# A change to a kernel

A Trainium2 kernel in raw Bass. Each change is traced through the code before it is run; then its result is given, and at the end why.

## The inputs

From the reference program:

~~~python
D_MODEL = 1024
BATCH = 1
SEQ = 512
DEPTH = 2
CHUNK = 64
N_MIXERS = 2
EPS = 1e-6
MLA_HEADS = 8
QK_NOPE = 128
QK_ROPE = 64
V_HEAD = 128
Q_LORA = 384
KV_LORA = 256
ROPE_THETA = 10000.0
Q_BLOCK = 128
SSM_WIDTH = D_MODEL
SSM_GROUP = 16
SSM_GROUPS = SSM_WIDTH // SSM_GROUP
SSM_STATE = 64
DT_MIN = 1e-3
DT_MAX = 1e-1
D_FF = 2816
CONV_W = 3
N_MLA_LAYERS = (DEPTH + 1) // 2
N_SSM_LAYERS = DEPTH // 2
kernel_name = "hybrid_mla_s5_convffn_stream_encoder"
~~~

The reference program's inputs, by name, type and shape:

~~~text
x: float32 [1, 512, 1024]
positions: int32 [1, 512]
mla_w_a: float32 [1, 1024, 704]
mla_g_q: float32 [1, 384]
mla_g_kv: float32 [1, 256]
mla_w_uq: float32 [1, 384, 1536]
mla_w_ukv: float32 [1, 256, 2048]
mla_w_o: float32 [1, 1024, 1024]
ssm_w_in: float32 [1, 1024, 1024]
ssm_lambda_re: float32 [1, 64, 64]
ssm_lambda_im: float32 [1, 64, 64]
ssm_log_dt: float32 [1, 64]
ssm_b_re: float32 [1, 64, 64, 16]
ssm_b_im: float32 [1, 64, 64, 16]
ssm_c_re: float32 [1, 64, 16, 64]
ssm_c_im: float32 [1, 64, 16, 64]
ssm_d: float32 [1, 1024]
ssm_w_glu: float32 [1, 1024, 2048]
ffn_w_up: float32 [2, 1024, 5632]
ffn_conv_w: float32 [2, 3, 5632]
ffn_conv_b: float32 [2, 5632]
ffn_w_down: float32 [2, 2816, 1024]
g_mix: float32 [2, 1024]
g_ffn: float32 [2, 1024]
g_final: float32 [1024]
~~~

## The kernel

This version passes the check below. Parts that the changes do not touch are left out, as marked.

~~~python
from contextlib import ExitStack
import numpy as np
import concourse.bass as bass
from concourse import mybir
P = 128
D, S, DEPTH = 1024, 512, 2
KD = D // P
TT = S // P
EPS = 1e-6
CHUNK = 64
HEADS, NOPE, ROPE, VH = 8, 128, 64, 128
Q_LORA, KV_LORA = 384, 256
KQ, KKV = Q_LORA // P, KV_LORA // P
SCALE = float(NOPE + ROPE) ** -0.5
THETA = 10000.0
# ... lines 16 to 18 left out
G, PS, C = 64, 64, 16
# ... lines 20 to 27 left out
TWO_PI = 2.0 * np.pi
MAGIC = 12582912.0
PI_1 = 6.28125
PI_2 = float(np.float32(1.9350051879882812e-03))
# ... lines 32 to 37 left out
F32 = mybir.dt.float32
# ... lines 39 to 51 left out
for _n, _c, _u in PHASES:
    FIRST[_n] = _b
    _b += _c
    PHASE_OF += [_n] * _c
NBLOCKS = _b
NWA, NUNIT_BLOCKS = 6, 10
def nth(b):
    return b + 1 if b < NWA else b + 1 - NUNIT_BLOCKS
WA_READ = {0: 1, 1: 2, 5: 3, 2: 4, 3: 5, 4: 6}
QUNITS = [("r", 0), ("n", 0), ("n", 1), ("r", 1), ("n", 2), ("n", 3), ("r", 2), ("n", 4), ("n", 5), ("r", 3), ("n", 6),
# ... lines 62 to 68 stand in the diff
    return QUNITS[u - 2 * HEADS]
UNIT_READ = {}
_count = {"kq": 0, "v": 0, "r": 0}
for _u in range(NUNITS):
    _k = {"k": "kq", "n": "kq", "v": "v", "r": "r"}[unit_kind(_u)[0]]
    _count[_k] += 1
    UNIT_READ[_u] = (_k, _count[_k])
UNIT_END = {FIRST["ukv"]: 7, FIRST["ukv"] + 1: 8, FIRST["ukv"] + 2: 15, FIRST["ukv"] + 3: 16}
UNIT_END.update({FIRST["uq"] + _c: 2 * HEADS + 2 * _c + 2 for _c in range(6)})
def _bank(b):
# ... lines 79 to 94 left out
def bank_free(b):
    return max([WA_READ.get(c, nth(c)) for c in range(b) if BANK[c] == BANK[b]], default=0)
# ... lines 97 to 108 left out
WIDTH = {"q": Q_LORA, "kv": KV_LORA}
# ... lines 110 to 136 left out
def build(nc, d):
    ctx = ExitStack()
    with ctx:
        base = [(nc.sbuf_base + 63) // 64 * 64]
        def place(name, shape, dt, at):
            size = 4 * int(np.prod(shape[1:]))
# ... lines 143 to 145 left out
        def keep(name, shape, dt=F32):
            t, base[0] = place(name, shape, dt, base[0])
            return t
        def sem(name):
            return ctx.enter_context(nc.semaphore(name))
        X = keep("X", [P, KD, S])
        g_at = base[0]
        GH = keep("GH", [P, KD, S], FR)
        GL = keep("GL", [P, KD, S], FR)
        ah_at = base[0]
        AH = keep("AH", [P, KD, S], FR)
        al_at = base[0]
        AL = keep("AL", [P, KD, S], FR)
        RAW = [keep(f"RAW{i}", [P, 8 * P]) for i in range(RW)]
        WH = [keep(f"WH{i}", [P, 8 * P], FR) for i in range(RH)]
        WL = [keep(f"WL{i}", [P, 8 * P], FR) for i in range(RH)]
        stat_at = base[0]
        RSTD = keep("RSTD", [P, S])
        SS = keep("SS", [P, S])
# ... lines 165 to 171 stand in the diff
        STD = keep("STD", [P, TT])
        RCOL = keep("RCOL", [P, TT])
        RX = keep("RX", [P, TT])
        MSQ = keep("MSQ", [P, TT])
        EPST = keep("EPST", [P, 1])
        INV = keep("INV", [P, 1])
        MX = keep("MX", [P, 32])
        SM = keep("SM", [P, 32])
        RS = keep("RS", [P, 32])
        DCOL = keep("DCOL", [P, KD])
        MASK = keep("MASK", [P, C])
        small = {n: keep("s_" + n, [P, NQ]) for n in
# ... lines 184 to 196 left out
        KR2[0], at = place("KR2E", [P, S], FR, at)
        KR2[1], at = place("KR2O", [P, S], FR, at)
        PR_ = [None] * TT
        PR_[TT - 1], attn_end = place("P3", [P, S], F32, at)
        PT = [None, None]
        PT[1], _ = place("PT1", [P, TT, S], F32, stat_at)
        CT = [None, None]
        for i in range(2):
            CT[i], _ = place(f"CT{i}", [P, S], F32, q_at + 2048 * (6 + i))
        FB, _ = place("FB", [P, S], F32, q_at + 2048 * 5)
# ... lines 207 to 212 stand in the diff
        KANG, at = place("KANG", [P, P], F32, at)
        TRIG = [None, None]
        TRIG[0], at = place("COSQ", [P, P], F32, at)
        TRIG[1], at = place("SINQ", [P, P], F32, at)
        WARM, _ = place("WARM", [P, S], F32, at)
        ET, at = place("ET", [P, NJ, 2, QJ, P], F32, A0)
        WC, at = place("WC", [P, NQ, NK], F32, at)
        WS, at = place("WS", [P, NQ, NK], F32, at)
        f0 = at
        Z, CV = [None, None], [None, None]
# ... lines 223 to 275 left out
        bank = [ctx.enter_context(nc.psum_tensor(f"bank{i}", [P, S], F32)) for i in range(8)]
# ... lines 277 to 280 left out
        s_raw = [sem(f"raw{i}_loaded") for i in range(RW)]
        s_hi, s_lo, s_mm, s_ev = sem("w_hi"), sem("w_lo"), sem("block_done"), sem("bank_read")
        s_rawh, s_hih, s_loh = [sem("raw0_half"), sem("raw1_half")], sem("w_hi_half"), sem("w_lo_half")
        s_thi, s_act = sem("tile_hi"), sem("tile_lo")
        s_sq, s_ss = sem("squared"), sem("sq_summed")
        s_st, s_std, s_dg, s_bc, s_rstd = sem("stat"), sem("std"), sem("diag"), sem("bcast"), sem("rstd")
        s_x = [sem(f"x{k}_loaded") for k in range(KD)]
        s_par, s_tab, s_pos, s_const = sem("gain_loaded"), sem("tables_loaded"), sem("pos_loaded"), sem("const_made")
        s_sml, s_ang, s_trig = sem("lambda_loaded"), sem("angles"), sem("trig")
        s_ra, s_cs, s_sel, s_csc = sem("rotary_angles"), sem("rotary_trig"), sem("trig_spread"), sem("trig_copied")
        s_tv, s_fb, s_un, s_uh = sem("latent_squares"), sem("factor_copied"), sem("unit_done"), sem("unit_hi")
# ... lines 292 to 298 stand in the diff
        s_spar, s_pw, s_wk, s_wcs = sem("s5_loaded"), sem("powers"), sem("turn_powers"), sem("turns")
        s_O, s_G, s_bbk, s_et, s_etc = sem("O"), sem("G"), sem("BBK"), sem("ET"), sem("ET_copied")
        s_kp, s_k0, s_kt, s_kw, s_ow = sem("KP"), sem("K0"), sem("KT"), sem("kd_written"), sem("od_written")
        s_tmr, s_or = [sem(f"TM{j}_loaded") for j in range(NJ)], [sem(f"O{j}_loaded") for j in range(NJ)]
        s_uw, s_ur = sem("ud_written"), [sem(f"U{i}_loaded") for i in range(3)]
        s_rt, s_E, s_X, s_Y, s_g = sem("RT"), sem("E"), sem("states"), sem("Y"), sem("gelu")
        s_yw, s_yr = sem("yd_written"), [sem("YB0_loaded"), sem("YB1_loaded")]
        s_sig = sem("sigmoid")
        s_fin, s_out = sem("final"), sem("out_written")
        s_lh, s_xh, s_sqh, s_ssh, s_mh, s_sdh, s_rch, s_bch, s_xg = (sem(n) for n in (
# ... lines 309 to 326 left out
        def _(sp):
# ... lines 328 to 341 left out
            sp.dma_start(GAIN[:], d["gain"]).then_inc(s_par, 16)
            x_in(1)
            load_half(1, 0)
            x_in(2)
            x_in(3)
            load_half(0, 1)
            load_half(1, 1)
            for k in range(4, KD):
                x_in(k)
            load(2)
# ... lines 352 to 358 stand in the diff
            sp.dma_start(INV[:], d["inv"]).then_inc(s_pos, 16)
            for t, n in ((CRE, "cre"), (CIN, "cim"), (MASK, "mask")):
                sp.dma_start(t[:], d[n]).then_inc(s_spar, 16)
            def spill(j):
                sp.wait_ge(s_O, j + 1)
                sp.dma_start(OD[j], OO[j % 2][:].rearrange("p r q c s -> p r (q c s)")).then_inc(s_ow, 16)
            def lags(j):
                sp.wait_ge(s_kt, j + 1)
                sp.dma_start(KD_[j], KT[:]).then_inc(s_kw, 16)
            for b in range(4, FIRST["win"] + 4):
# ... lines 369 to 379 left out
            def u_out(j):
                sp.wait_ge(s_ev, nth(FIRST["win"] + j))
# ... lines 382 to 433 left out
        def _(act):
            act_ = nc.scalar.activation
            def hi(b):
# ... lines 437 to 444 left out
                act_(WH[b % RH][:, :n], RAW[b % RW][:, :n], ACT.Copy).then_inc(s_hi, 1)
            def std(norm):
# ... lines 447 to 449 left out
                act_(STD[:], MSQ[:] if norm in ("kv", "q") else bank[2][:, 0:TT], ACT.Sqrt, bias=EPST[:, 0:1],
                     scale=1.0 / WIDTH.get(norm, D)).then_inc(s_std, 1)
            def square(src, dst, key, j):
                act_(dst[:], src, ACT.Square).then_inc(s_sq, 1)
            sm = small
            def x_hi(k):
                act.wait_ge(s_x[k], 16)
                act_(GH[:, k, :], X[:, k, :], ACT.Identity, scale=gain("mix0", k)).then_inc(s_thi, 1)
            def x_square(k):
                if k >= 2:
                    act.wait_ge(s_ss, k - 1)
                square(X[:, k, :], SQ[k % 2], "x", k)
            def latent_square(b, j, used):
                act.wait_ge(s_mm, nth(b))
                act.wait_ge(s_ss, used)
                square(bank[BANK[b]][:], SQ[j], "c", b)
            def latent_hi(b, j):
                act.wait_ge(s_ev, WA_READ[b])
                act_(AH[:, b, :], CT[j][:], ACT.Copy).then_inc(s_thi, 1)
            def factor(norm, dst):
                act.wait_ge(s_bc, NORMS.index(norm) + 1)
# ... lines 471 to 477 stand in the diff
            hi_half(0, 0)
            act.wait_ge(s_par, 16)
            for k in range(KD):
                x_hi(k)
                if k == 1:
                    hi_half(1, 0)
                if k == 3:
                    hi_half(0, 1)
                    hi_half(1, 1)
            for k in range(2):
# ... lines 488 to 522 left out
            def unit_hi(u):
                kind, i = unit_kind(u)
                act.wait_ge(s_un, u + 1)
                src = bank[UNIT_BANK[u]][:]
                if kind == "k":
                    act_(KH[:, i, :], src, ACT.Copy).then_inc(s_uh, 1)
                elif kind == "n":
                    act_(QH[:, i, :], src, ACT.Copy).then_inc(s_uh, 1)
                elif kind == "v":
                    b, t = i // TT, i % TT
                    act_(V[:, t, 512 * b:512 * b + 512], src, ACT.Copy).then_inc(s_read["v"], 1)
                else:
# ... lines 535 to 540 stand in the diff
            def rope_hi(r):
                act.wait_ge(s_rq, r + 2)
                t = RAWR[(r + 1) % 3]
                act_(QRS[0:64, 2 * r, :], t[0:64, :], ACT.Copy)
                act_(QRS[64:128, 2 * r + 1, :], t[64:128, :], ACT.Copy).then_inc(s_rh, 1)
            unit_hi(0)
# ... lines 547 to 552 stand in the diff
            latent_hi(3, 1)
            unit_hi(5)
            unit_hi(6)
            hi(9)
            unit_hi(7)
            latent_hi(4, 0)
            hi(10)
            unit_hi(8)
            spread(0, COS)
            unit_hi(9)
            unit_hi(10)
            spread(1, SIN)
            unit_hi(11)
            unit_hi(12)
            unit_hi(13)
            key_rope_hi()
            unit_hi(14)
            hi(11)
            unit_hi(15)
            hi(12)
            for r in range(3):
# ... lines 574 to 579 stand in the diff
                        rope_hi(r - 1)
            def exps(n):
                qb = n % 4
                N = (qb + 1) * P
                act.wait_ge(s_mx, n + 1)
                if n >= 4:
                    act.wait_ge(s_pt, n - 3)
                act_(PR_[qb][:, :N], bank[2 + n % 3][:, :N], ACT.Exp, bias=MX[:, n:n + 1],
                     accum_out=SM[:, n:n + 1]).then_inc(s_p, 1)
            def pt_copy(n):
                h, qb = n // 4, n % 4
                act.wait_ge(s_pt, n + 1)
                if h >= 2:
                    act.wait_ge(s_pv, h - 1)
                act_(PT[h % 2][:, 0:qb + 1, qb * P:(qb + 1) * P],
                     bank[5 + n % 3][:, 0:(qb + 1) * P].rearrange("p (a b) -> p a b", a=qb + 1),
                     ACT.Copy).then_inc(s_ptc, 1)
            def o_hi(h):
# ... lines 598 to 603 stand in the diff
                if n >= 4:
                    pt_copy(n - 4)
                if n < 4 * HEADS:
                    exps(n)
                if n in (0, 1):
                    unit_hi(26 + n)
                if n == 12:
                    rope_hi(3)
                if n == 2:
                    act.wait_ge(s_spar, 16 * 3)
                    act_(CIN[:], CIN[:], ACT.Copy, scale=-1.0).then_inc(s_neg, 1)
                if n == 20:
                    hi(FIRST["uq"] + 5 + RH)
                if 11 <= n < 4 * HEADS and n % 4 == 3:
                    o_hi((n - 11) // 4)
# ... lines 619 to 625 stand in the diff
                    act_(GH[:, j, :], X[:, j, :], ACT.Identity, scale=gain(kind, j)).then_inc(s_thi, 1)
                square(X[:, j, :], SQ[j % 2], key, j)
                if kind == "final":
                    act_(X[:, j, :], X[:, j, :], ACT.Identity, scale=gain(kind, j)).then_inc(s_xg, 1)
            for j, b in enumerate(span("wo")):
                act.wait_ge(s_mm, nth(b))
                if j < KD - 1:
                    hi(b + RH)
                next_tile("n_wo", "ffn0", j, b)
            hi(FIRST["up00"] + RH - 1)
            def block_rows(j):
                if j >= 1:
                    act.wait_ge(s_et, j)
                for r, t in enumerate((BBR, BBI)):
                    for gi in range(2):
                        rows = slice(64 * gi, 64 * gi + 64)
                        m = act_(BBK[rows, r, :, C * gi:C * gi + C], t[rows, QJ * j:QJ * j + QJ, :], ACT.Copy)
                m.then_inc(s_bbk, 1)
            def matrices_out(j):
                act.wait_ge(s_et, j + 1)
                for r in range(2):
                    act_(ET[:, j, r, :, :], bank[4 + r][:].rearrange("p (q m) -> p q m", q=QJ), ACT.Copy)
                if j >= 1:
                    act.wait_ge(s_kt, j)
                act_(KP[:, :, LQ:], bank[6][:, 0:P].rearrange("p (c s) -> p c s", s=LQ)[:, :, 0:LQ - 1],
                     ACT.Copy).then_inc(s_etc, 1)
            def lags_out(j):
# ... lines 653 to 658 left out
                act_(KT[:].rearrange("p t (c s) -> p t c s", s=LQ), lags, ACT.Copy).then_inc(s_kt, 1)
# ... lines 660 to 666 left out
            def ffn(l, done):
# ... lines 668 to 672 left out
                for t, (f0_, n) in enumerate(THIRDS):
# ... lines 674 to 677 left out
                    def hid(i):
                        act.wait_ge(s_h, h0 + i + 1)
                        act_(AH[:, i, :], HH[:], ACT.Copy).then_inc(s_thi, 1)
                    for i in range(n):
                        for p in range(2):
# ... lines 683 to 688 left out
                            act.wait_ge(s_ev, nth(b))
                            if p == 0 and i > 0:
                                act.wait_ge(s_h, h0 + i)
                            act_(CV[p][:], Z[p][:, 2:S + 2], ACT.Identity, scale=CONV[:, c, 2:3],
                                 bias=CONV[:, c, 3:4]).then_inc(s_c, 1)
# ... lines 694 to 710 left out
            def final_squares(h):
                for i, j in enumerate(LAST3):
                    act.wait_ge(s_xh, 3 * h + i + 1)
                    if j < KD - 1:
                        act.wait_ge(s_ss, SQ0["n_dn12"] + j - 1)
                    else:
                        act.wait_ge(s_ssh, 2 * h + 1)
                    act_(SQ[j % 2][:, HALF[h]], X[:, j, HALF[h]], ACT.Square).then_inc(s_sqh, 1)
                    if j < KD - 1:
                        act_(X[:, j, HALF[h]], X[:, j, HALF[h]], ACT.Identity, scale=gain("final", j)).then_inc(s_xg, 1)
            def final_std(h):
                act.wait_ge(s_mh, h + 1)
                act_(STD[:, 2 * h:2 * h + 2], bank[2 + 2 * h][:, 0:2], ACT.Sqrt, bias=EPST[:, 0:1],
                     scale=1.0 / D).then_inc(s_sdh, 1)
            ffn(0, ("n_wo", "n_dn02", "mix1"))
            std("n_dn02")
            def decay(j):
# ... lines 728 to 731 left out
                act_(RT[j % 2][:, :, 1:], small["r8"][:, QJ * j:QJ * j + QJ].unsqueeze(2).broadcast_to(
                    [P, QJ, NK - 1]), ACT.Copy).then_inc(s_rt, 1)
# ... lines 734 to 741 left out
            def y_tile(j):
                act.wait_ge(s_yr[j % 2], 16 * (j // 2 + 1))
                act_(AH[:, j, :].rearrange("p (k s) -> p s k", s=LQ), YB[j % 2][:], ACT.Copy).then_inc(s_thi, 1)
# ... lines 745 to 756 left out
            for i in range(KD):
# ... lines 758 to 761 left out
                if i > 0:
                    act.wait_ge(s_ev, nth(b - 2))
# ... lines 764 to 771 left out
        def _(dve):
# ... lines 773 to 780 left out
            def add_square(key, j, ss=None, first=False):
# ... lines 782 to 784 left out
                if first:
                    v.tensor_copy(ss[:], SQ[j % 2][:]).then_inc(s_ss, 1)
                else:
                    dve.wait_ge(s_ss, n)
                    v.tensor_tensor(ss[:], ss[:], SQ[j % 2][:], ALU.add).then_inc(s_ss, 1)
            def rstd_cols(norm, col):
# ... lines 791 to 797 left out
                for t in range(TT):
                    m = v.tensor_scalar(DIAG[:, t, :], IDENT[:], col[:, t:t + 1], None, ALU.mult)
                m.then_inc(s_dg, 1)
            def rstd_copy(norm, dst):
                dve.wait_ge(s_bc, NORMS.index(norm) + 1)
                v.tensor_copy(dst[:], bank[3][:]).then_inc(s_rstd, 1)
                v.drain()
            def rstd(norm, dst, col):
                dve.wait_ge(s_std, NORMS.index(norm) + 1)
                v.reciprocal(col[:], STD[:]).then_inc(s_dg, 1)
# ... lines 808 to 813 stand in the diff
            def rotary_angles(dst, cosine):
                v.tensor_scalar(KANG[:], POSF[:], 1.0 / TWO_PI, 0.25 if cosine else 0.0, ALU.mult, ALU.add)
                v.drain()
                v.tensor_scalar(KANG[:], KANG[:], MAGIC, MAGIC, ALU.add, ALU.subtract)
                v.drain()
                src = POSF
                for part in (PI_1, PI_2, PI_3):
                    v.scalar_tensor_tensor(out=dst[:], in0=KANG[:], scalar=-part, in1=src[:], op0=ALU.mult, op1=ALU.add)
                    v.drain()
                    src = dst
                if cosine:
                    v.tensor_scalar(dst[:], dst[:], np.pi / 2, None, ALU.add)
                    v.drain()
                v.tensor_scalar(dst[:], dst[:], PI_IN, -PI_IN, ALU.min, ALU.max).then_inc(s_ra, 1)
# ... lines 828 to 852 left out
            def latent(b, j, factor):
# ... lines 854 to 857 left out
                v.scalar_tensor_tensor(out=CT[j][:], in0=bank[BANK[b]][:], scalar=g, in1=FB[:],
                                       op0=ALU.mult, op1=ALU.mult).then_inc(s_ev, 1)
            def latent_lo(b, j):
                dve.wait_ge(s_thi, TILE0["c"] + b + 1)
                v.tensor_tensor(AL[:, b, :], CT[j][:], AH[:, b, :].bitcast(F32), ALU.subtract).then_inc(s_act, 1)
            def mean_square(norm):
                c0 = TT * NORMS.index(norm)
                dve.wait_ge(s_st, NORMS.index(norm) + 1)
                v.tensor_tensor(MSQ[:], bank[2][:, c0:c0 + TT], RX[:], ALU.mult)
                v.drain()
# ... lines 868 to 874 stand in the diff
            v.tensor_copy(POSF[:], POSI[:])
            v.drain()
            v.tensor_scalar(POSF[:], POSF[:], INV[:, 0:1], None, ALU.mult)
            v.drain()
            lo(5)
            mean_square("kv")
            add_square("c", KKV, first=True)
            rstd_cols("kv", RCOL)
            rotary_angles(TRIG[0], True)
            lo(6)
# ... lines 885 to 891 left out
            dve.wait_ge(s_ss, KD + 4)
            v.tensor_tensor(SS[:], SS[:], SQ[0][:], ALU.add).then_inc(s_ss, 1)
            rotary_angles(TRIG[1], False)
            mean_square("q")
            rstd_cols("q", RCOL)
            lo(8)
            dve.wait_ge(s_ang, 4)
            v.reciprocal(small["rden"][:], small["t3"][:]).then_inc(s_den, 1)
            def unit_lo(u):
                kind, i = unit_kind(u)
                hi_, lo_ = (KH, KL) if kind == "k" else (QH, QL)
                dve.wait_ge(s_uh, UNIT_READ[u][1])
# ... lines 904 to 914 stand in the diff
                    m = v.tensor_tensor(KR2[i][rows, :], RAWR[0][rows, :], KR1[rows, :].bitcast(F32), ALU.subtract)
                m.then_inc(s_qr, 1)
            def rope_lo(r):
                t = RAWR[(r + 1) % 3]
                dve.wait_ge(s_rh, r + 2)
                for i, (rows, other) in enumerate(((slice(0, 64), slice(64, 128)), (slice(64, 128), slice(0, 64)))):
                    m = v.tensor_tensor(QRS[other, 2 * r + i, :], t[rows, :], QRS[rows, 2 * r + i, :].bitcast(F32),
                                        ALU.subtract)
                m.then_inc(s_qr, 1)
            dve.wait_ge(s_mm, nth(5))
            dve.wait_ge(s_fb, 1)
            v.tensor_tensor(RAWR[0][:], bank[BANK[5]][:], RSTD[:], ALU.mult).then_inc(s_ev, 1)
# ... lines 927 to 940 left out
            dve.wait_ge(s_csc, 2)
# ... lines 942 to 1006 left out
            def add_x(b, j):
                v.tensor_tensor(X[:, j, :], bank[BANK[b]][:], X[:, j, :], ALU.add).then_inc(s_ev, 1)
            def matrix_op(i):
# ... lines 1010 to 1029 left out
                elif o == 2:
# ... lines 1031 to 1034 left out
                    v.tensor_tensor(OO[j % 2][:, 0], TA[:], TB[:], ALU.add)
# ... lines 1036 to 1055 left out
                else:
                    v.drain()
                    v.tensor_tensor(GM[:, 1], TA[:], TB[:], ALU.add).then_inc(s_G, 1)
            def input_matrix(real):
# ... lines 1060 to 1067 left out
                m = v.tensor_tensor((BBR if real else BBI)[:], ta, tb, ALU.subtract if real else ALU.add)
                if not real:
                    m.then_inc(s_bb, 1)
            def turn_op(i):
# ... lines 1072 to 1083 left out
                m = v.tensor_tensor((WC if o == 0 else WS)[:, sl, n + 1:2 * n], ta, tb, ALU.subtract if o == 0 else ALU.add)
                if i == 2 * len(TURN_PIECES) - 1:
                    m.then_inc(s_wcs, 1)
            def lag0(j):
# ... lines 1088 to 1090 left out
                v.scalar_tensor_tensor(out=KP[:, :, LQ - 1], in0=MASK[:], scalar=DCOL[:, j:j + 1],
                                       in1=bank[2][:, 0:C], op0=ALU.mult, op1=ALU.add).then_inc(s_k0, 1)
# ... lines 1093 to 1109 left out
            def ffn(l, done):
                rstd(done[0], RSTD, RCOL)
                for t, (f0_, n) in enumerate(THIRDS):
# ... lines 1113 to 1120 left out
                    for i in range(n):
                        for p in range(2):
# ... lines 1123 to 1125 left out
                            v.tensor_tensor(Z[p][:, 2:S + 2], bank[BANK[b]][:], RSTD[:], ALU.mult).then_inc(s_ev, 1)
# ... lines 1127 to 1132 left out
                            v.scalar_tensor_tensor(out=CV[p][:], in0=Z[p][:, 1:S + 1], scalar=CONV[:, c, 1:2],
                                                   in1=CV[p][:], op0=ALU.mult, op1=ALU.add)
                            v.drain()
                            m = v.scalar_tensor_tensor(out=CV[p][:], in0=Z[p][:, 0:S], scalar=CONV[:, c, 0:1],
                                                       in1=CV[p][:], op0=ALU.mult, op1=ALU.add)
# ... lines 1138 to 1161 left out
            def final_add(j, h):
                dve.wait_ge(s_lh, 3 * h + j - (KD - 3) + 1)
                v.tensor_tensor(X[:, j, HALF[h]], bank[LAST[j, h]][:, HALF[h]], X[:, j, HALF[h]], ALU.add).then_inc(s_xh, 1)
            def final_sum(j, h):
                dve.wait_ge(s_sqh, 3 * h + j - (KD - 3) + 1)
                dve.wait_ge(s_ss, SQ0["n_dn12"] + KD - 3)
                if j > KD - 3:
                    dve.wait_ge(s_ssh, 2 * h + 1)
                v.tensor_tensor(SS[:, HALF[h]], SS[:, HALF[h]], SQ[j % 2][:, HALF[h]], ALU.add).then_inc(s_ssh, 1)
# ... lines 1171 to 1192 left out
            def u_out(j):
# ... lines 1194 to 1197 left out
                v.tensor_tensor(UB[j % 2][:], bank[BANK[b]][:].rearrange("p (k s) -> p s k", s=LQ),
                                RSTD[:].rearrange("p (k s) -> p s k", s=LQ), ALU.mult).then_inc(s_ev, 1)
                lo(b + RH)
            def states(j):
# ... lines 1202 to 1216 left out
                v.tensor_tensor(SE[:, 0], SA[:, 0], SB[:, 1], ALU.add)
# ... lines 1218 to 1220 left out
                for r in range(2):
                    v.tensor_tensor_scan(SA[:, r], rt, SE[:, r], 0.0, ALU.mult, ALU.add)
# ... lines 1223 to 1229 left out
                v.tensor_tensor(XI[p][:, :, 1:], SB[:, 0].rearrange(q, k=NK), SE[:, 1].rearrange(q, k=NK),
                                ALU.add).then_inc(s_X, 1)
# ... lines 1232 to 1245 left out
            for i in range(KD):
                b = FIRST["glu"] + 2 * i
                dve.wait_ge(s_mm, nth(b))
                v.tensor_copy(VAL[:], bank[BANK[b]][:]).then_inc(s_ev, 1)
# ... lines 1250 to 1255 left out
                v.tensor_tensor(X[:, i, :], VAL[:], X[:, i, :], ALU.add).then_inc(s_ev, 1)
# ... lines 1257 to 1280 left out
        def _(pool):
# ... lines 1282 to 1284 left out
            def cmul(o_r, o_i, ar, ai, br, bi, t1, t2):
# ... lines 1286 to 1293 left out
                m = tt(o_i, t1, t2, ALU.add)
# ... lines 1295 to 1297 left out
            def reduce_angle(dst, ang, k, t, cosine):
                g.tensor_scalar(k, ang, 1.0 / TWO_PI, 0.25 if cosine else 0.0, ALU.mult, ALU.add)
                g.drain()
                g.tensor_scalar(k, k, MAGIC, MAGIC, ALU.add, ALU.subtract)
                g.drain()
                src = ang
                for part in (PI_1, PI_2, PI_3):
                    g.tensor_scalar(t, k, -part, None, ALU.mult)
                    g.drain()
                    tt(dst, src, t, ALU.add)
                    g.drain()
                    src = dst
                if cosine:
                    g.tensor_scalar(dst, dst, np.pi / 2, None, ALU.add)
                    g.drain()
                g.tensor_scalar(dst, dst, PI_IN, -PI_IN, ALU.min, ALU.max).then_inc(s_ang, 1)
# ... lines 1314 to 1324 left out
            tt(f["t3"], f["t1"], f["t2"], ALU.add).then_inc(s_ang, 1)
# ... lines 1326 to 1330 left out
            g.tensor_scalar(f["r"], f["ar"], -1.0, None, ALU.add)
# ... lines 1332 to 1335 left out
            tt(f["t1"], f["t1"], f["t2"], ALU.add)
# ... lines 1337 to 1389 left out
        def _(pe):
            mm = nc.tensor.matmul
            def unit(b, u, hi_, lo_, k, start, stop, out=None):
                out = bank[BANK[b]][:] if out is None else out
                wh, wl = WH[b % RH][:, u * P:(u + 1) * P], WL[b % RH][:, u * P:(u + 1) * P]
                mm(out, wh, hi_[:, k, :], start=start, stop=False)
                mm(out, wh, lo_[:, k, :], start=False, stop=False)
                return mm(out, wl, hi_[:, k, :], start=False, stop=stop)
            def ready(b):
                pe.wait_ge(s_lo, b + 1)
                if bank_free(b) > 0:
                    pe.wait_ge(s_ev, bank_free(b))
            def stats(norm, ss=None):
                ss = ss or SS
                c0 = {"kv": TT, "q": 2 * TT}.get(norm, 0)
                pe.wait_ge(s_ss, SQ_END[norm])
                for t in range(TT):
                    m = mm(bank[2][:, c0 + t:c0 + t + 1], ss[:, t * P:(t + 1) * P], ONES[:, 0:1], start=True, stop=True)
                m.then_inc(s_st, 1)
            def spread_column(out, t):
                return mm(out[:, t * P:(t + 1) * P], RCOL[:, t:t + 1].broadcast_to([P, P]), IDENT[:], start=True, stop=True)
            def bcast(norm):
# ... lines 1412 to 1417 left out
                mm(bank[3][:], ONES[:], DIAG[:].rearrange("p a b -> p (a b)"), start=True, stop=True).then_inc(s_bc, 1)
# ... lines 1419 to 1455 left out
            for _ in range(4):
                mm(bank[3][:], ONES[:], WARM[:], start=True, stop=True)
            def some(b, ks):
                if 0 in ks and b < 2:
                    pe.wait_ge(s_loh, b + 1)
                elif 0 in ks or (4 in ks and b < 2):
                    ready(b)
                for k in ks:
                    if b == 0:
                        pe.wait_ge(s_act, TILE0["x"] + k + 1)
                    m = unit(b, k, GH, GL, k, k == 0, k == KD - 1)
# ... lines 1467 to 1473 stand in the diff
                    pe.wait_ge(s_csc, 1)
                for c in range(TT):
                    m = mm(bank[4][:, c * P:(c + 1) * P], SEL[:, c, :], TRIG[n][:], start=True, stop=True)
                m.then_inc(s_sel, 1)
            some(0, range(0, 2))
            some(1, range(0, 2))
            for k in range(2, KD):
                some(0, (k,))
                some(1, (k,))
            some(2, range(0, 6))
# ... lines 1484 to 1499 left out
            def unit_free(u):
                before = [w for w in range(u) if UNIT_BANK[w] == UNIT_BANK[u]]
                if before:
                    kind, n = UNIT_READ[before[-1]]
                    pe.wait_ge(s_read[kind], n)
                elif UNIT_BANK[u] == 4:
                    pe.wait_ge(s_csc, 2)
                else:
                    pe.wait_ge(s_ev, WA_READ[{0: 0, 1: 1, 5: 5}[UNIT_BANK[u]]])
            def project(u):
# ... lines 1510 to 1519 left out
                elif kind == "v":
# ... lines 1521 to 1523 left out
                    for k in range(KKV):
                        wh, wl = (w[b % RH][:, 512 * k:512 * k + 512] for w in (WH, WL))
                        mm(out, AH[:, k, ts], wh, start=(k == 0), stop=False)
                        mm(out, AH[:, k, ts], wl, start=False, stop=False)
                        m = mm(out, AL[:, k, ts], wh, start=False, stop=(k == KKV - 1))
                else:
                    c = u - 2 * HEADS
                    b = FIRST["uq"] + c // 2
                    pe.wait_ge(s_lo, b + 1)
                    if c == 0:
                        pe.wait_ge(s_act, TILE0["c"] + KKV + KQ)
# ... lines 1535 to 1549 stand in the diff
            bcast("q")
            for u in range(2, 9):
# ... lines 1552 to 1558 stand in the diff
                project(u)
# ... lines 1560 to 1566 stand in the diff
                h, qb = n // 4, n % 4
                N = (qb + 1) * P
                if n >= 3:
                    pe.wait_ge(s_p, n - 2)
                if n == 1:
                    pe.wait_ge(s_fb, 3)
                if n == 2:
                    pe.wait_ge(s_read["r"], UNIT_READ[22][1])
                if qb == 0:
                    pe.wait_ge(s_read["kq"], HEADS + h + 1)
                    pe.wait_ge(s_qr, h // 2 + 2)
                qs = slice(qb * P, (qb + 1) * P)
                out = bank[2 + n % 3][:, :N]
                mm(out, QH[:, h, qs], KH[:, h, :N], start=True, stop=False)
                mm(out, QH[:, h, qs], KL[:, h, :N], start=False, stop=False)
                mm(out, QL[:, h, qs], KH[:, h, :N], start=False, stop=False)
                mm(out, QRS[:, h, qs], KR1[:, :N], start=False, stop=False)
                mm(out, QRS[:, h, qs], KR2[h % 2][:, :N], start=False, stop=True).then_inc(s_sc, 1)
# ... lines 1585 to 1591 stand in the diff
                    pe.wait_ge(s_ptc, n - 2)
                for kb in range(qb + 1):
                    m = nc.tensor.transpose(bank[5 + n % 3][:, kb * P:(kb + 1) * P],
                                            PR_[qb][:, kb * P:(kb + 1) * P], IDENT[:])
                m.then_inc(s_pt, 1)
            def pv(h):
# ... lines 1598 to 1605 stand in the diff
                    m = mm(bank[h % 2][:, kb * P:], V[:, kb, h * VH:(h + 1) * VH], PT[h % 2][:, kb, kb * P:],
                           start=(kb == 0), stop=(kb == TT - 1))
                m.then_inc(s_pv, 1)
            pe.wait_ge(s_ev, 6)
            for n in range(4 * HEADS):
# ... lines 1611 to 1618 stand in the diff
                    pv((n - 9) // 4)
            WO = FIRST["wo"]
            def heads(i, ks):
                for h in ks:
                    pe.wait_ge(s_act, TILE0["o"] + h + 1)
                    m = unit(WO + i, h, AH, AL, h, h == 0, h == KD - 1)
                if KD - 1 in ks:
                    m.then_inc(s_mm, 1)
            turn(4 * HEADS - 3)
            pv(HEADS - 2)
# ... lines 1629 to 1647 left out
            def matrices(j):
# ... lines 1649 to 1654 left out
                for r in range(2):
                    for q in range(QJ):
                        mm(bank[6][32 * q:32 * q + 32, 0:P], BBK[:, r, q, :], OO[j % 2][:, r, q].rearrange("p c s -> p (c s)"),
                           start=(r == 0), stop=(r == 1), skip_group_check=True)
                for r, t in enumerate((CRE, CIN)):
                    for q in range(QJ):
                        mm(bank[2][32 * q:32 * q + 32, 0:C], BBK[:, r, q, :], t[:, QJ * j + q, :],
                           start=(r == 0), stop=(r == 1), skip_group_check=True)
                for r in range(2):
                    for q in range(QJ):
                        m = nc.tensor.transpose(bank[4 + r][:, q * P:(q + 1) * P],
                                                GM[:, r, q].rearrange("p c s -> p (c s)"), IDENT[:])
# ... lines 1667 to 1681 left out
            def last_half(j, h, ks):
# ... lines 1683 to 1685 left out
                for k in ks:
                    wh, wl = (w[b % RH][:, k * P:(k + 1) * P] for w in (WH, WL))
                    out = bank[LAST[j, h]][:, HALF[h]]
                    mm(out, wh, AH[:, k, HALF[h]], start=(k == 0), stop=False)
                    mm(out, wh, AL[:, k, HALF[h]], start=False, stop=False)
                    m = mm(out, wl, AH[:, k, HALF[h]], start=False, stop=(k == THIRDS[2][1] - 1))
                if THIRDS[2][1] - 1 in ks:
                    m.then_inc(s_lh, 1)
            def final_sums(h):
                pe.wait_ge(s_ssh, 2 * h + 2)
                pe.wait_ge(s_sqh, 3 * h + 3)
                for t in range(2):
                    cols = slice((2 * h + t) * P, (2 * h + t + 1) * P)
                    mm(bank[2 + 2 * h][:, t:t + 1], SS[:, cols], ONES[:, 0:1], start=True, stop=False)
                    m = mm(bank[2 + 2 * h][:, t:t + 1], SQ[1][:, cols], ONES[:, 0:1], start=False, stop=True)
# ... lines 1701 to 1707 left out
            def inputs(j):
# ... lines 1709 to 1713 left out
                for q in range(QJ):
                    for r in range(2):
                        for gi in range(2):
                            rows = slice(64 * gi, 64 * gi + 64)
                            c0 = (QJ * r + q) * NK
                            m = mm(bank[2 + j % 2][rows, c0:c0 + NK], ET[:, j, r, q, rows], U2[j % 3][:, 2 * q + gi, :],
                                   start=True, stop=True)
                m.then_inc(s_E, 1)
            def outputs(j):
                p = j % 2
                pe.wait_ge(s_tmr[j], 16)
                if j == 1:
                    pe.wait_ge(s_ev, nth(FIRST["win"] + 2))
                if j >= 2:
                    pe.wait_ge(s_g, j - 1)
                for gi in range(2):
                    for q in range(QJ):
                        mm(bank[4 + 2 * p + gi][:, q * NK:(q + 1) * NK], TM[j][:, 2 * q + gi, :], U2[j % 3][:, 2 * q + gi, :],
# ... lines 1732 to 1734 left out
                for r, x in enumerate((XR, XI)):
                    for q in range(QJ):
                        for gi in range(2):
                            rows = slice(64 * gi, 64 * gi + 64)
                            m = mm(bank[4 + 2 * p + gi][:, q * NK:(q + 1) * NK], O2[j][rows, r, q, :], x[p][rows, q, 0:NK],
# ... lines 1740 to 1788 left out
def kernel(**inp):
    import concourse.bacc as bacc
    from concourse.bass_utils import run_bass_kernel_spmd as run
    a = {k: np.asarray(v) for k, v in inp.items()}
    arrays = {}
    def put(name, x):
        arrays[name] = np.ascontiguousarray(x)
    def blocks(w, n=P):
        k, m = w.shape
        return w.reshape(k // P, P, m // n, n).transpose(2, 1, 0, 3).reshape(m // n, P, k // P * n)
    def halves(x):
        x = x.reshape((NQ, 2, PS) + x.shape[2:])
        return np.moveaxis(x, 0, 2).reshape((2 * PS, NQ) + x.shape[3:])
    put("x", a["x"][0].T.reshape(KD, P, S))
    put("pos", a["positions"][0])
    put("inv", np.tile((1.0 / (np.float32(THETA) ** (np.arange(0, ROPE, 2, dtype=np.float32) / np.float32(ROPE)))
                        ).astype(np.float32), 4)[:, None])
    cols = lambda g: g.reshape(-1, P).T
# ... lines 1807 to 1817 stand in the diff
    put("conv", cw.reshape(DEPTH, 4, 2, NF, P).transpose(4, 0, 3, 2, 1).reshape(P, DEPTH * 2 * NF, 4))
    wa = a["mla_w_a"][0]
    kr = wa[:, Q_LORA + KV_LORA:]
    put("w_wa", blocks(np.concatenate([wa[:, Q_LORA:Q_LORA + KV_LORA], wa[:, :Q_LORA], kr, kr], axis=1)))
    uq = a["mla_w_uq"][0].reshape(Q_LORA, HEADS, NOPE + ROPE)
    uq = np.concatenate([uq[:, 2 * i:2 * i + 2, NOPE:].reshape(Q_LORA, 2 * ROPE) if kind == "r" else uq[:, i, :NOPE]
                         for kind, i in QUNITS], 1)
    put("w_uq", blocks(uq).reshape(6, 2, P, KQ * P).transpose(0, 2, 1, 3).reshape(6, P, 2 * KQ * P))
    ukv = a["mla_w_ukv"][0].reshape(KV_LORA, HEADS, NOPE + VH)
    uk = blocks(ukv[:, :, :NOPE].reshape(KV_LORA, HEADS * NOPE)).reshape(2, 4, P, KKV * P).transpose(0, 2, 1, 3)
    uv = blocks(ukv[:, :, NOPE:].reshape(KV_LORA, HEADS * VH), 512)
    put("w_ukv", np.stack([uk.reshape(2, P, 8 * P), uv], axis=1).reshape(4, P, 8 * P))
    put("w_wo", blocks(a["mla_w_o"][0]))
    put("w_win", blocks(a["ssm_w_in"][0]))
    glu = a["ssm_w_glu"][0].reshape(D, 2, KD, P).transpose(0, 2, 1, 3).reshape(D, 2 * D)
    put("w_glu", blocks(glu))
    for l in range(DEPTH):
        up = a["ffn_w_up"][l].reshape(D, 2, NF, P).transpose(0, 2, 1, 3)
        for t, (f0, n) in enumerate(THIRDS):
            put(f"w_up{l}{t}", blocks(up[:, f0:f0 + n].reshape(D, 2 * n * P)))
            put(f"w_dn{l}{t}", blocks(a["ffn_w_down"][l][f0 * P:(f0 + n) * P]))
    put("lr", halves(a["ssm_lambda_re"][0]))
    put("li", halves(a["ssm_lambda_im"][0]))
    put("ld", halves(np.broadcast_to(a["ssm_log_dt"][0][:, None], (G, PS))))
    put("bre", halves(a["ssm_b_re"][0]))
    put("bim", halves(a["ssm_b_im"][0]))
    for n, src in (("re", "ssm_c_re"), ("im", "ssm_c_im")):
        put("c" + n, halves(a[src][0].transpose(0, 2, 1)))
    put("dcol", a["ssm_d"][0].reshape(KD, P).T)
    put("mask", np.tile(np.eye(C, dtype=np.float32), (P // C, 1)))
# ... lines 1848 to 1854 left out
    return np.ascontiguousarray(np.asarray(r.results[0]["out"]).reshape(D, S).T)[None]
~~~

## The check

Each version is built for the chip and then run in the instruction-level simulator with its race detector on. The run must end, and the outputs must be finite and agree with the reference within bounds. A version can fail by a data race, a semaphore race, a deadlock, NaN or inf, wrong values, a read of memory that it has not written, or a refusal by the build. The simulator fills memory that was never written with NaN and refuses most reads of bytes that still belong to an earlier tile. The race detector takes semaphore waits and drains, with what follows from them, as order. Queue order serves between TensorE's matmuls and transposes, except in the row-tile case below; on another engine it does not order a compute instruction's write after an earlier compute instruction's read, whatever the distance. It also counts as data races, when nothing orders them, two engines on one PSUM bank and 32-partition quadrant, reads included; two matmuls from different row tiles of one tiling mode into one bank and quadrant; and two Pool instructions in which different Q7 cores both read or both write the same 16 partitions, the cores being counted from each operand's start partition. A wait on an engine's compute instruction covers its earlier compute instructions. Most reads of SBUF or PSUM bytes last written under another tensor's name are refused, padding included.

## Change 1, to the kernel above

~~~diff
--- before.py
+++ after.py
@@ -62,7 +62,6 @@
           ("n", 7)]
 NUNITS = 2 * HEADS + len(QUNITS)
 UNIT_BANK = [(0, 1, 5)[_u % 3] for _u in range(18)] + [(4, 0, 1, 5)[_u % 4] for _u in range(8)] + [0, 1]
-TURN_BANK = (6, 7, 6, 7, 1)
 def unit_kind(u):
     if u < 2 * HEADS:
         return "kv"[u % 2], u // 2
@@ -165,7 +164,7 @@
         SQ = [keep(f"SQ{i}", [P, S]) for i in range(2)]
         DIAG = keep("DIAG", [P, TT, P])
         IDENT = keep("IDENT", [P, P])
-        PERM = keep("PERM", [P, P])
+        SIGN = keep("SIGN", [P, 1])
         ONES = keep("ONES", [P, P])
         GAIN = keep("GAIN", [P, 5 * KD + KQ + KKV])
         CONV = keep("CONV", [P, DEPTH * 2 * NF, 4])
@@ -207,6 +206,7 @@
         SSKV, _ = place("SSKV", [P, S], F32, q_at + 2048 * 4)
         RAWR = [place(f"RAWR{i}", [P, S], F32, ah_at + 2048 * (5 + i))[0] for i in range(3)]
         TMP, COS, SIN = (place(n, [P, S], F32, al_at + 2048 * (5 + i))[0] for i, n in enumerate(("TMP", "COS", "SIN")))
+        SWAPPED = (TMP, SQ[0])
         SEL, at = place("SEL", [P, TT, P], F32, ql_at)
         POSI, at = place("POSI", [P, P], I32, at)
         POSF, at = place("POSF", [P, P], F32, at)
@@ -292,7 +292,7 @@
         s_read = {"kq": sem("kq_read"), "v": sem("v_read"), "r": sem("rope_read")}
         s_rq, s_rh, s_qr = sem("rope_turned"), sem("rope_hi"), sem("rope_halves")
         s_den, s_b, s_bb, s_neg = sem("ssm_den"), sem("B_loaded"), sem("B_made"), sem("C_negated")
-        s_pm, s_rot = sem("permuted"), sem("rotated")
+        s_swp = [sem("even_halves_swapped"), sem("odd_halves_swapped")]
         s_sc, s_mx, s_p, s_pn, s_pt, s_ptc, s_pv = (sem(n) for n in (
             "scores", "row_max", "exps", "probs", "probs_t", "probs_t_copied", "pv"))
         s_c, s_cv, s_sg, s_h = (sem(n) for n in ("tap2", "conv", "gate", "hidden"))
@@ -352,7 +352,7 @@
             for n in ("lr", "li", "ld"):
                 sp.dma_start(small[n][:], d[n]).then_inc(s_sml, 16)
             load(3)
-            for t, n in ((IDENT, "ident"), (SEL, "sel"), (PERM, "perm"), (CONV, "conv"), (DCOL, "dcol")):
+            for t, n in ((IDENT, "ident"), (SEL, "sel"), (CONV, "conv"), (DCOL, "dcol")):
                 sp.dma_start(t[:], d[n]).then_inc(s_tab, 16)
             for c in range(TT):
                 sp.dma_start(POSI[32 * c:32 * c + 32, :], d["pos"][P * c:P * c + P].partition_broadcast(32)).then_inc(s_pos, 16)
@@ -471,7 +471,10 @@
                 act_(dst[:], bank[3][:], ACT.Copy).then_inc(s_fb, 1)
             def spread(n, dst):
                 act.wait_ge(s_sel, n + 1)
-                act_(dst[:], bank[4][:], ACT.Copy).then_inc(s_csc, 1)
+                if n == 0:
+                    act_(dst[:], bank[4][:], ACT.Copy).then_inc(s_csc, 1)
+                else:
+                    act_(dst[:], bank[4][:], ACT.Identity, scale=SIGN[:, 0:1]).then_inc(s_csc, 1)
             def hi_half(b, h):
                 act.wait_ge((s_rawh if h == 0 else s_raw)[b], 16)
                 act_(WH[b][:, HALF_W[h]], RAW[b][:, HALF_W[h]], ACT.Copy).then_inc(s_hih if h == 0 else s_hi, 1)
@@ -535,6 +538,17 @@
                     if i >= 2:
                         act.wait_ge(s_qr, i - 1)
                     act_(RAWR[(i + 1) % 3][:], src, ACT.Copy).then_inc(s_read["r"], 1)
+            def swap(k):
+                if k == 0:
+                    act.wait_ge(s_ev, WA_READ[5])
+                    act.wait_ge(s_ss, KD + 5)
+                else:
+                    act.wait_ge(s_read["r"], k)
+                if k >= 2:
+                    act.wait_ge(s_rq, k - 1)
+                for r0 in range(0, P, 32):
+                    r1 = r0 + 32 if r0 % 64 == 0 else r0 - 32
+                    nc.scalar.dma_start(SWAPPED[k % 2][r0:r0 + 32, :], RAWR[k % 3][r1:r1 + 32, :]).then_inc(s_swp[k % 2], 16)
             def key_rope_hi():
                 act.wait_ge(s_rq, 1)
                 act_(KR1[:], RAWR[0][:], ACT.Copy).then_inc(s_rh, 1)
@@ -547,6 +561,7 @@
             unit_hi(1)
             factor("q", FB)
             unit_hi(2)
+            swap(0)
             latent_hi(2, 0)
             unit_hi(3)
             unit_hi(4)
@@ -574,6 +589,8 @@
                 for n in range(3):
                     u = 2 * HEADS + 3 * r + n
                     unit_hi(u)
+                    if n == 0:
+                        swap(r + 1)
                     if u % 2:
                         hi(FIRST["uq"] + (u - 2 * HEADS) // 2 + RH)
                     if n == 0 and r > 0:
@@ -598,6 +615,7 @@
                 act.wait_ge(s_pv, h + 1)
                 act_(AH[:, h, :], bank[h % 2][:], ACT.Copy).then_inc(s_thi, 1)
             unit_hi(25)
+            swap(4)
             rope_hi(2)
             hi(FIRST["uq"] + 4 + RH)
             for n in range(4 * HEADS + 4):
@@ -619,7 +637,7 @@
                 if n == 4 * HEADS + 1:
                     o_hi(HEADS - 2)
             o_hi(HEADS - 1)
-            act.wait_ge(s_tab, 16 * 5)
+            act.wait_ge(s_tab, 16 * 4)
             def next_tile(key, kind, j, b):
                 act.wait_ge(s_ev, nth(b))
                 if kind != "final":
@@ -808,6 +826,8 @@
                 rstd_copy(norm, dst)
             v.memset(ONES[:], 1.0)
             v.memset(EPST[:], EPS)
+            for r0 in range(0, P, 32):
+                v.memset(SIGN[r0:r0 + 32, :], -1.0 if r0 % 64 == 0 else 1.0)
             v.memset(WARM[:], 0.0).then_inc(s_const, 1)
             v.memset(KR2[0][64:128, :].bitcast(F32), 0.0)
             v.memset(KR2[1][0:64, :].bitcast(F32), 0.0)
@@ -868,7 +888,7 @@
                 v.tensor_tensor(MSQ[:], MSQ[:], RX[:], ALU.mult).then_inc(s_tv, 1)
             dve.wait_ge(s_sq, KD + KKV)
             v.tensor_tensor(SSKV[:], SQ[0][:], SQ[1][:], ALU.add).then_inc(s_ss, 2)
-            dve.wait_ge(s_tab, 16 * 5)
+            dve.wait_ge(s_tab, 16 * 4)
             rstd_cols("x", RX)
             lo(4)
             dve.wait_ge(s_pos, 16 * 5)
@@ -904,11 +924,12 @@
                 v.tensor_tensor(lo_[:, i, :], bank[UNIT_BANK[u]][:], hi_[:, i, :].bitcast(F32),
                                 ALU.subtract).then_inc(s_read["kq"], 1)
             def turned(k):
-                dve.wait_ge(s_pm, k + 1)
-                v.tensor_tensor(TMP[:], bank[TURN_BANK[k]][:], SIN[:], ALU.mult).then_inc(s_rot, 1)
+                t = SWAPPED[k % 2]
+                dve.wait_ge(s_swp[k % 2], 64 * (k // 2 + 1))
+                v.tensor_tensor(t[:], t[:], SIN[:], ALU.mult)
                 v.tensor_tensor(RAWR[k % 3][:], RAWR[k % 3][:], COS[:], ALU.mult)
                 v.drain()
-                v.tensor_tensor(RAWR[k % 3][:], RAWR[k % 3][:], TMP[:], ALU.add).then_inc(s_rq, 1)
+                v.tensor_tensor(RAWR[k % 3][:], RAWR[k % 3][:], t[:], ALU.add).then_inc(s_rq, 1)
             def key_rope_lo():
                 dve.wait_ge(s_rh, 1)
                 for i, rows in enumerate((slice(0, 64), slice(64, 128))):
@@ -1467,7 +1488,7 @@
                 if KD - 1 in ks:
                     m.then_inc(s_mm, 1)
             def spread(n):
-                pe.wait_ge(s_tab, 16 * 5)
+                pe.wait_ge(s_tab, 16 * 4)
                 pe.wait_ge(s_cs, n + 1)
                 pe.wait_ge(s_ev, WA_READ[4])
                 if n == 1:
@@ -1535,15 +1556,6 @@
                     for k in range(KQ):
                         m = unit(b, KQ * (c % 2) + k, AH, AL, KKV + k, k == 0, k == KQ - 1, out)
                 m.then_inc(s_un, 1)
-            def permute(k):
-                pe.wait_ge(s_ev, (4, 5, 6, 6, 6)[k])
-                if k >= 1:
-                    pe.wait_ge(s_read["r"], k)
-                if k in (2, 3):
-                    pe.wait_ge(s_rot, k - 1)
-                if k == 4:
-                    pe.wait_ge(s_read["kq"], UNIT_READ[27][1])
-                mm(bank[TURN_BANK[k]][:], PERM[:], RAWR[k % 3][:], start=True, stop=True).then_inc(s_pm, 1)
             project(0)
             project(1)
             pe.wait_ge(s_fb, 2)
@@ -1552,7 +1564,6 @@
                 project(u)
             spread(0)
             project(9)
-            permute(0)
             project(10)
             spread(1)
             for u in range(11, 2 * HEADS):
@@ -1560,7 +1571,6 @@
             for r in range(3):
                 project(2 * HEADS + 3 * r)
                 project(2 * HEADS + 3 * r + 1)
-                permute(r + 1)
                 project(2 * HEADS + 3 * r + 2)
             project(25)
             def scores(n):
@@ -1585,7 +1595,6 @@
             def turn(n):
                 qb = n % 4
                 if n == 0:
-                    pe.wait_ge(s_rot, 4)
                     pe.wait_ge(s_read["r"], UNIT_READ[25][1])
                 pe.wait_ge(s_pn, n + 1)
                 if n >= 3:
@@ -1598,8 +1607,9 @@
                 pe.wait_ge(s_ptc, 4 * h + 4)
                 if h == 0:
                     pe.wait_ge(s_read["v"], 2 * TT)
+                    pe.wait_ge(s_read["kq"], UNIT_READ[26][1])
                 if h == 1:
-                    pe.wait_ge(s_rot, 5)
+                    pe.wait_ge(s_read["kq"], UNIT_READ[27][1])
                 if h >= 2:
                     pe.wait_ge(s_act, TILE0["o"] + h - 1)
                 for kb in range(TT):
@@ -1611,8 +1621,6 @@
                 scores(n)
                 if n in (0, 1):
                     project(26 + n)
-                if n == 5:
-                    permute(4)
                 if n >= 3:
                     turn(n - 3)
                 if n >= 9 and n % 4 == 1:
@@ -1807,11 +1815,6 @@
     put("gain", np.concatenate([cols(a["g_mix"][0]), cols(a["g_mix"][1]), cols(a["g_ffn"][0]), cols(a["g_ffn"][1]),
                                 cols(a["g_final"]), cols(a["mla_g_q"][0]), cols(a["mla_g_kv"][0])], axis=1))
     put("ident", np.eye(P, dtype=np.float32))
-    perm = np.zeros((P, P), np.float32)
-    for r in range(P):
-        o = r % 64
-        perm[r + 32 if o < 32 else r - 32, r] = -1.0 if o < 32 else 1.0
-    put("perm", perm)
     put("sel", (np.arange(P)[:, None, None] == np.arange(TT)[None, :, None] * 32 + np.arange(P)[None, None, :] % 32
                 ).astype(np.float32))
     cw = np.concatenate([a["ffn_conv_w"], a["ffn_conv_b"][:, None, :]], axis=1)
~~~

### Trace

1. The diff, hunk by hunk.
- `TURN_BANK` goes: no permute uses banks 6, 7, 1.
- `PERM` [P,P] becomes `SIGN` [P,1]: 512 B per partition become 4.
- `SWAPPED = (TMP, SQ[0])`: two existing buffers get a new use.
- `s_pm`, `s_rot` become two semaphores `s_swp`.
- Table loads drop from five to four; three `s_tab` waits drop to `16 * 4` (ACT, DVE, PE).
- `spread(1, SIN)` scales by `SIGN`.
- `swap(k)` adds four DMAs on the ACT queue; calls follow units 2, 16, 19, 22, 25.
- DVE memsets `SIGN`; `turned` works in place on the swapped copy.
- PE loses `permute` and its waits; `turn(0)` loses `s_rot`; `pv(0)` and `pv(1)` wait on `kq_read`.
- The host drops `perm`.

2. Values. The old matrix has `perm[r + 32 if o < 32 else r - 32, r] = -1.0 if o < 32 else 1.0`, so row r received -RAWR[r+32] for o<32 and +RAWR[r-32] otherwise. The swap loop gives r0=0←32, 32←0, 64←96, 96←64, covering all 128 rows. `SIGN` is -1 on rows 0-31 and 64-95, +1 elsewhere. It multiplies SIN by destination row, and `turned` multiplies by SIN at that row, so the product is the same.

3. Is `SIGN` written before ACT reads it? The four memsets precede `v.memset(WARM[:], 0.0).then_inc(s_const, 1)`. ACT makes the trig from angles whose `s_ra` increment DVE issues later, and `spread(1)` needs `s_cs` and then `s_sel`, downstream of it. The wait on a later DVE instruction covers the memsets. A per-partition pointer scale with Identity from PSUM is legal: the Trainium skill's ScalarE page allows pointer operands and PSUM sources. Start partitions 0, 32, 64, 96 suit the memsets.

4. Tables: IDENT, SEL, CONV, DCOL make 4×16 = 64. The three printed waits ask for 64. Any other `s_tab` wait would lie in left-out lines, and none is shown.

5. swap(0). Source RAWR[0] is written by DVE with the third `s_ev`; `WA_READ[5]` is 3. ACT has already passed `unit_hi(2)`, whose unit uses bank 5, and `unit_free` made PE wait `WA_READ[5]` for it, so this wait adds no block. `s_ss` 13: 8 for x, +2 for SSKV, then 11, 12, 13. `factor("q", FB)` precedes on ACT and depends on the q statistics, which need that sum. Destination TMP is at `al_at + 2048*5`, AL tile 5; `latent_lo` writes tiles 0-4 only. No stall appears.

6. swap(1). `s_read["r"]` ≥ 1 is the completion of ACT's own copy into RAWR[1]; queue order is not relied on. Destination SQ[0]: its last DVE reader is `v.tensor_tensor(SS[:], SS[:], SQ[0][:], ALU.add).then_inc(s_ss, 1)` reaching 13, awaited in swap(0). The overwrite is ordered.

7. Middle trips.
- swap(2): TMP again, source RAWR[2], `s_read["r"]`≥2 and `s_rq`≥1, the final add of `turned(0)`, TMP's last reader.
- swap(3): SQ[0], source RAWR[0] rewritten for i=2 after `s_qr`≥1; `s_rq`≥2 covers `turned(1)`.
- swap(4): TMP, RAWR[1], `s_rq`≥3.
RAWR indices k%3 = 0,1,2,0,1 match unit_hi's (i+1)%3 for i=k-1.

8. Semaphore counts. Each swap adds 4×16=64. DVE waits: k=0 swp[0]≥64, k=1 swp[1]≥64, k=2 swp[0]≥128, k=3 swp[1]≥128, k=4 swp[0]≥192. Could increments of swap(2) help meet the wait for swap(0)? The DMA page of the Trainium skill warns that two DMAs in flight on one semaphore can mislead a partial wait. Here swap(2) is issued only after `s_rq`≥1, which follows DVE's wait for 64. Within one swap only the full total is awaited. The suspicion closes on `act.wait_ge(s_rq, k - 1)`.

9. `turned(k)`. The DMA wait precedes both the in-place write of t and the RAWR product, so the DMA's reads of RAWR and writes of t have finished. The `v.drain()` stands between both products and the add that reads them. All operands start at partition 0. COS and SIN come after `dve.wait_ge(s_csc, 2)`, though the exact call lines are left out.

10. Can ACT block itself?
- After unit 16, swap(1) is issued; at r=1 `unit_hi(19)`, swap(2), then `rope_hi(0)` waiting `s_rq`≥2, i.e. `turned(1)`, fed by swap(1).
- At r=2 swap(3) needs `s_rq`≥2, already passed; `rope_hi(1)` then needs 3, fed by swap(2).
- After unit 25 swap(4) needs 3, already passed; `rope_hi(2)` needs 4, fed by swap(3).
- `rope_hi(3)` at n=12 needs 5, fed by swap(4).
- `key_rope_hi` needs 1, fed by swap(0) issued far earlier.
Each copy is issued before ACT waits on its result. DVE's turn has no later ACT prerequisite in the printed lines.

11. Does PT1 collide with SQ[0]? PT1 starts at `stat_at` and spans 4×2048 B: RSTD, SS, SQ[0], SQ[1]. Its first write is `pt_copy(4)` at loop trip n=8. ACT passed `rope_hi(2)` with `s_rq`≥4 before the loop, so `turned(3)`, the last reader of swapped SQ[0], has ended. SQ[0] bytes read by DVE were written wholly under SQ0's name. TMP is likewise filled whole; AL tile 5 and AH tiles 5-7 are rewritten for the heads much later, with head 5 beyond n=12, where `rope_hi(3)` has waited for the last turn.

12. Removed PE waits, PSUM side. Banks 6 and 7 held blocks read by `s_ev` 4 and 5; `pe.wait_ge(s_ev, 6)` stands before the attention loop, and `spread(0)` also waits 6. turn(0) uses bank 5 and keeps the wait for unit 25, whose bank is 5. turn(1) and turn(2) use 6 and 7, now without permute readers, so `s_rot` 4 protects nothing. Unit 26 is on bank 0 and unit 27 on bank 1. Old `permute(4)` waited for kq 16 at n=5, covering both. New `pv(0)` waits kq 15 and `pv(1)` kq 16; pv(0) comes at n=9, later than the old wait, so no new cycle. `unit_lo` waits `s_uh`, so that count covers ACT's read of the bank too. Unit 18 on bank 4 still waits `s_csc` 2.

13. Space falls, and `d["perm"]` loses its only printed reader together with its input. The DMAs are plain fp32 SBUF to SBUF from ACT, allowed on HWDGE with no cast.

14. Weighing. No step reached a failure. The riskiest new access is the DMA into SQ[0], shared with the squares before and PT1 after; it closes on `act.wait_ge(s_ss, KD + 5)` before and `rope_hi(2)`'s `s_rq` wait after. What remains is the left-out DVE call order and overlays. The forecast is a pass.

Verdict before the run: it passes the check (chance of passing: 87 in 100).

### Result

The version passed the check.

## Why change 1 passed

A near version deadlocked:

~~~text
DeadlockException: Deadlock detected!
simulate(): machine quiescent with 41 timeline(s) still parked — deadlock:
  core 0 I-232: parked on SemWait { wait: SyncWait { sync_type: semaphore, id: 103, ant_name: Some("w_lo"), wait_mode: sem_ge_imm, wait_value: Some(5), wait_reg: None }, receive_overhead_ns: 0 }
  core 0 I-2606: parked on SemWait { wait: SyncWait { sync_type: semaphore, id: 128, ant_name: Some("tables_loaded"), wait_mode: sem_ge_imm, wait_value: Some(80), wait_reg: None }, receive_overhead_ns: 11 }
[cut]
~~~

From that version to this one:

~~~diff
--- before.py
+++ after.py
@@ -638,5 +638,5 @@
                     o_hi(HEADS - 2)
             o_hi(HEADS - 1)
-            act.wait_ge(s_tab, 16 * 5)
+            act.wait_ge(s_tab, 16 * 4)
             def next_tile(key, kind, j, b):
                 act.wait_ge(s_ev, nth(b))
@@ -889,5 +889,5 @@
             dve.wait_ge(s_sq, KD + KKV)
             v.tensor_tensor(SSKV[:], SQ[0][:], SQ[1][:], ALU.add).then_inc(s_ss, 2)
-            dve.wait_ge(s_tab, 16 * 5)
+            dve.wait_ge(s_tab, 16 * 4)
             rstd_cols("x", RX)
             lo(4)
@@ -1489,5 +1489,5 @@
                     m.then_inc(s_mm, 1)
             def spread(n):
-                pe.wait_ge(s_tab, 16 * 5)
+                pe.wait_ge(s_tab, 16 * 4)
                 pe.wait_ge(s_cs, n + 1)
                 pe.wait_ge(s_ev, WA_READ[4])
~~~

The change takes `(PERM, "perm")` out of the list of table loads. Four loads remain, each with `.then_inc(s_tab, 16)`, so `s_tab` can reach 4 × 16 = 64. This version lowers the three printed waits, on ACT, DVE and PE, to `16 * 4`, and 64 still means that all four tables have landed in full.

The near version kept `16 * 5` in those three places. Its message shows an instruction parked on "tables_loaded" with `wait_value: Some(80)`, a value that four loads never reach. DVE's `dve.wait_ge(s_tab, 16 * 5)` stands before `rstd_cols("x", RX)` and `lo(4)`. With DVE held there, `lo(4)` never raises `w_lo` to 5, which fits the other parked wait, for 5 on "w_lo". `pe.wait_ge(s_lo, b + 1)` with b = 4 is such a wait, but the message does not name the engine, and other waits on `s_lo` may lie in left-out lines. Which engine owns the instruction parked on 80 is not printed; DVE is likely, since the printed `s_tab` waits of ACT and PE stand behind work that needs DVE's later instructions. The rule comes from the code's count and the message.

The new data path holds as well: `swap` waits on `s_ss`, `s_read["r"]` and `s_rq` before it reuses a buffer, and `turned` waits for the full 64 per swap.

On a chip. No chip run of this version is shown, and a pass in the simulator leaves that open.

The trace in hindsight. The forecast was right. Step 4 decided the point that the near version shows: four loads give 64, and three waits ask 64.

Step 11 recounts: PT1 spans 4 × 2048 B, its first write `pt_copy(4)` comes at loop trip n=8, and `rope_hi(2)` waits for `s_rq` ≥ r + 2 = 4, which is the end of `turned(3)`.

The pass settles the doubts of steps 4, 9 and 14 about left-out `s_tab` waits, DVE call order and overlays, under the simulator only. Steps 9 and 10 rested on left-out DVE calls.

To carry over. When a change removes one DMA from a group that shares a completion semaphore, recount the total that the remaining loads give and check the waits on that semaphore on each engine against it.
